# A change to a kernel

A Trainium2 kernel in raw Bass. Each change is traced through the code before it is run; then its result is given, and at the end why.

## The inputs

From the reference program:

~~~python
D_MODEL = 1024
BATCH = 1
SEQ = 128
DEPTH = 2
DEC_BATCH = 1
DEC_SEQ = 512
PAST_LEN = 128
GRID_W = 64
N_EVEN = (DEPTH + 1) // 2
N_ODD = DEPTH // 2
A_DIM = D_MODEL // 2
A_GROUPS = 4
A_GROUP_DIM = A_DIM // A_GROUPS
CHUNK = 128
B_DIM = D_MODEL // 2
B_CONV = 31
C_DIM = D_MODEL // 2
C_HEAD_DIM = 64
C_HEADS = C_DIM // C_HEAD_DIM
DECAY_LORA = 64
ICLR_LORA = 64
GATE_LORA = 128
GN_EPS = 64e-5
HEAD_DIM = 64
D_HEADS = (D_MODEL // 2) // HEAD_DIM
D_KV_HEADS = 2
D_Q_DIM = D_HEADS * HEAD_DIM
D_KV_DIM = D_KV_HEADS * HEAD_DIM
ROPE_AXIS_DIM = HEAD_DIM // 2
ROPE_THETA = 10000.0
Q_BLOCK = 128
D_FF = 2816
FFN_CONV = 3
EPS = 1e-6
kernel_name = 'hybrid_dit_gmlp_conformer_rwkv7_gqa_step'
~~~

The reference program's inputs, by name, type and shape:

~~~text
x_prompt: float32 [1, 128, 1024]
x_sample: float32 [1, 512, 1024]
cache_k: float32 [1, 1, 128, 2, 64]
cache_v: float32 [1, 1, 128, 2, 64]
state_wkv_fwd: float32 [1, 1, 8, 64, 64]
state_wkv_bwd: float32 [1, 1, 8, 64, 64]
c: float32 [1, 1024]
c_ctx: float32 [1024]
mod_w: float32 [2, 1024, 6144]
mod_b: float32 [2, 6144]
norm1_g: float32 [2, 1024]
norm2_g: float32 [2, 1024]
w_out: float32 [2, 1024, 1024]
ffn_up: float32 [2, 1024, 5632]
ffn_conv_w: float32 [2, 3, 5632]
ffn_conv_b: float32 [2, 5632]
ffn_down: float32 [2, 2816, 1024]
final_g: float32 [1024]
ab_w_in: float32 [1, 1024, 2048]
a_vnorm_g: float32 [1, 512]
a_vnorm_b: float32 [1, 512]
a_ws: float32 [1, 4, 128, 128]
a_bs: float32 [1, 4, 128]
b_conv_w: float32 [1, 31, 512]
b_conv_b: float32 [1, 512]
b_norm_g: float32 [1, 512]
cd_w_in: float32 [1, 1024, 2304]
c_mu_rkv: float32 [1, 3, 512]
c_mu_wag: float32 [1, 3, 1024]
c_w0: float32 [1, 2, 512]
c_w1: float32 [1, 2, 1024, 64]
c_w2: float32 [1, 2, 64, 512]
c_a0: float32 [1, 2, 512]
c_a1: float32 [1, 2, 1024, 64]
c_a2: float32 [1, 2, 64, 512]
c_g1: float32 [1, 1024, 128]
c_g2: float32 [1, 128, 512]
c_k_k: float32 [1, 512]
c_k_a: float32 [1, 512]
c_r_k: float32 [1, 8, 64]
c_ln_g: float32 [1, 512]
c_ln_b: float32 [1, 512]
d_q_g: float32 [1, 64]
d_k_g: float32 [1, 64]
~~~

## The kernel

This version passes the check below. Parts that the changes do not touch are left out, as marked.

~~~python
from contextlib import ExitStack
import itertools
import numpy as np
import concourse.bass as bass
from concourse import mybir
from concourse.alu_op_type import AluOpType as ALU
F32 = mybir.dt.float32
F32R = mybir.dt.float32r
ACT = mybir.ActivationFunctionType
AX = mybir.AxisListType
P = 128
D = 1024
KD = D // P
CTX, LAT = 128, 512
T = CTX + LAT
NT = T // P
HALF = T // 2
DEPTH = 2
AD = 512
KA = AD // P
# ... lines 21 to 25 left out
KF = FF // P
# ... lines 27 to 40 left out
CUTS = [(0, CTX, 0), (CTX, HALF, 1), (HALF, T, 1)]
GROUPS = [(0, CTX, 0), (CTX, T, 1)]
PAR = {}
def _fields():
    at = 0
    for name, n in [("norm1", DEPTH * KD), ("norm2", DEPTH * KD), ("final", KD), ("mod_b", DEPTH * 48),
# ... lines 47 to 49 left out
                    ("ln_g", KA), ("ln_b", KA), ("qk_g", KA + 2)]:
# ... lines 51 to 60 left out
        self.eng, self.sem, self.n, self.turn = eng, sem, 0, None
# ... lines 62 to 70 left out
    def wait(self, but=0):
# ... lines 72 to 75 left out
def build(nc, io):
    ctx = ExitStack()
    with ctx:
        def sb(name, shape, dt=F32):
            return ctx.enter_context(nc.sbuf_tensor(name, shape, dt))
        def sem(name):
            return ctx.enter_context(nc.semaphore(name))
# ... lines 83 to 92 left out
        rs = sb("rs", [P, T])
        arena_at = -(-nc.sbuf_base // 32) * 32
        arena = sb("arena", [P, ARENA])
        ps = ctx.enter_context(nc.psum_tensor("ps", [P, 8, 512], F32))
# ... lines 97 to 99 left out
        def pcol(name, n=0):
            return par[:, PAR[name] + n:PAR[name] + n + 1]
# ... lines 102 to 118 left out
        def pair(s):
            return ps[:, 2 * s:2 * s + 2, 0:HALF]
        def cut(s, a, b):
            return ps[:, 2 * s + a // HALF, a % HALF:a % HALF + b - a]
# ... lines 123 to 125 left out
        product = sem("product")
# ... lines 127 to 130 left out
        drained = [sem("drained0"), sem("drained1")]
# ... lines 132 to 142 left out
        def take(pe, base, i, s):
            pe.wait_ge(w_in[s], i * 16 + 16 * (base + 1))
            pe.wait_ge(drained[s], i + base + 1)
        def have(eng, base, i, s):
            eng.wait_ge(product, i * 2 + 2 * base + s + 1)
        def tile_parts(base, s):
            return (d_hi[s], d_lo[s]) if tile_cols[base] == DEEP else (w_hi[s], w_lo[s])
        BY_HALF = ((0, HALF), (HALF, T))
        def product_of_parts(base, s, ks, k_all, hi, lo, halves=BY_HALF):
            wh, wl = tile_parts(base, s)
            for h, (a, b) in enumerate(halves):
                for kk in ks:
                    m = slice(kk * P, (kk + 1) * P)
                    t = slice(a, b)
                    out = ps[:, 2 * s + h, 0:b - a]
                    nc.tensor.matmul(out, wh[:, m], hi[:, kk, t], start=(kk == 0), stop=False)
                    nc.tensor.matmul(out, wh[:, m], lo[:, kk, t], start=False, stop=False)
                    last = nc.tensor.matmul(out, wl[:, m], hi[:, kk, t], start=False, stop=(kk == k_all - 1))
            return last
        def take_parts(pe, base, i, s):
            pe.wait_ge(lo_ready, i * 2 + (2 * split_pairs[base] + s + 1))
            pe.wait_ge(drained[s], i + base + 1)
        def first_product(pe, base, k, hi, lo, chunk, halves=BY_HALF):
            take_parts(pe, base, 0, 0)
            for kk in range(k):
                chunk(kk)
                last = product_of_parts(base, 0, [kk], k, hi, lo, halves)
            last.then_inc(product, 1)
        def project_parts_pe(pe, base, n, k, hi, lo, chunk=None, halves=BY_HALF):
            if chunk:
                first_product(pe, base, k, hi, lo, chunk, halves)
                take_parts(pe, base, 0, 1)
                product_of_parts(base, 1, range(k), k, hi, lo, halves).then_inc(product, 1)
            with pe.Fori(1 if chunk else 0, n // 2) as i:
                for s in range(2):
                    take_parts(pe, base, i, s)
                    product_of_parts(base, s, range(k), k, hi, lo, halves).then_inc(product, 1)
        def tile_hi(act, base, i, s):
            act.wait_ge(w_in[s], i * 16 + 16 * (base + 1))
            if not isinstance(i, int) or 2 * (base + i) + s >= 2:
                act.wait_ge(product, i * 2 + (2 * base + s - 1))
            nc.scalar.activation(tile_parts(base, s)[0][:, :], wslot[:, s, 0:tile_cols[base]], ACT.Copy).then_inc(hi_ready, 1)
# ... lines 185 to 188 left out
        def parts_act(act, base, n, use=None, then=None, st=None, per=0):
            with act.Fori(0, n // 2 - 1) as i:
                if st:
                    st.loop(i, per)
                for s in range(2):
                    tile_hi(act, base, i + 1, s)
# ... lines 195 to 198 left out
            for s in range(2):
                if then is not None:
                    tile_hi(act, then, 0, s)
                if use:
                    use(n // 2 - 1, s)
        def parts_pool(pool, base, n, then=None, use=None):
# ... lines 205 to 233 left out
        XA = 2 + T
        XA_HALVES = ((0, 2 + HALF), (2 + HALF, XA))
        xa_hi, xa_lo = parts("xa_hi", 5120, KD, XA), parts("xa_lo", 31344, KD, XA)
        shift_of = region(31232, 2, 2)
# ... lines 238 to 267 left out
        def mod_pe(pe, *js):
            for j in js:
# ... lines 270 to 273 left out
                for kk in range(2):
                    k = 2 * (j % TURN) + kk
                    for q in range(TURN):
                        last = nc.tensor.matmul(ps[32 * q:32 * q + 32, mod_bank(turn), 0:256], cvec[:, k, :], mod_slot(j)[:, kk, q, :],
                                                start=(k == 0), stop=(k == KD - 1), skip_group_check=True)
                last.then_inc(mod_used, 1)
        def mod_columns_pe(pe, turn):
            pe.wait_ge(mrow_ready, turn + 1)
            for b in range(2):
                last = nc.tensor.transpose(ps[:, mod_bank(turn), 256 + b * P:256 + (b + 1) * P], mrow[:, turn % 2, b * P:(b + 1) * P], ident)
            last.then_inc(mcol_ready, 1)
        def mod_act(act, turn):
# ... lines 286 to 288 left out
            nc.scalar.activation(mrow[:, turn % 2, :], ps[:, mod_bank(turn), 0:256], ACT.Copy).then_inc(mrow_ready, 1)
        def mod_dve(dve, st, turn):
# ... lines 291 to 293 left out
            cols = ps[:, mod_bank(turn), 256:512].rearrange("p (b q w) -> p q b w", b=2, q=TURN)
            bias = par[:, PAR["mod_b"] + 48 * layer + KD * i:PAR["mod_b"] + 48 * layer + KD * (i + 1)]
            for v in range(2):
                st(nc.vector.tensor_tensor(mod[:, KD * i:KD * (i + 1), v].rearrange("p (q b) -> p q b", q=TURN), cols[:, :, :, v],
                                           bias.rearrange("p (q b) -> p q b", q=TURN), ALU.add))
# ... lines 299 to 306 left out
            dve.sem_inc(mod_done, 1)
# ... lines 308 to 313 left out
        def square_act(act, o, a):
            return nc.scalar.activation(o, a, ACT.Square)
        def root_act(act, turn, n, eps):
            warm(act, ACT.Sqrt)
            act.wait_ge(sum_ready, turn + 1)
            nc.scalar.activation(rs[:, :].rearrange("p (a b) -> p a b", a=2), pair(2), ACT.Sqrt, bias=eps_c[:, eps:eps + 1],
                                 scale=1.0 / (n * P)).then_inc(root_ready, 1)
# ... lines 321 to 323 left out
        def square_of_x(act, base, i, s, turn):
            act.wait_ge(drained[s], i + (base + 2))
            act.wait_ge(x_added, i * 2 + ((KD - 1) * turn + s + 1))
            nc.scalar.activation(x_sqs[turn][:, s, :], x[:, i * 2 + s, :], ACT.Square).then_inc(x_squared, 1)
# ... lines 328 to 347 left out
        def sum_of_x(pe, turn):
            pe.wait_ge(x_added, (KD - 1) * (turn + 1) + 2)
            for h in range(2):
                nc.tensor.matmul(ps[:, 4 + h, 0:HALF], ones, x_sums[turn][:, h * HALF:(h + 1) * HALF], start=True, stop=False)
            pe.wait_ge(x_squared, KD * (turn + 1))
            for h in range(2):
                last = nc.tensor.matmul(ps[:, 4 + h, 0:HALF], ones, x_sqs[turn][:, 1, h * HALF:(h + 1) * HALF], start=False, stop=True)
# ... lines 355 to 357 left out
        def xa_hi_of(act, stage, k):
            layer, n = XA_OF[stage]
            mod, amul = mods[layer], amuls[layer]
            nc.scalar.activation(xa_hi[:, k, 0:2], mod[:, k + 3 * KD * n, :], ACT.Copy)
            for a, b, v in GROUPS:
                last = nc.scalar.activation(xa_hi[:, k, 2 + a:2 + b], x[:, k, a:b], ACT.Identity, scale=amul[:, n, k, v:v + 1])
            last.then_inc(xa_hi_ready, 1)
        def xa_lo_of(dve, stage, k):
# ... lines 366 to 368 left out
            nc.vector.tensor_tensor(xa_lo[:, k, 0:2], mod[:, k + 3 * KD * n, :], xa_hi[:, k, 0:2], ALU.subtract)
            for a, b, v in GROUPS:
                last = nc.vector.scalar_tensor_tensor(
                    out=xa_lo[:, k, 2 + a:2 + b], in0=x[:, k, a:b], scalar=amul[:, n, k, v:v + 1],
                    in1=xa_hi[:, k, 2 + a:2 + b], op0=ALU.mult, op1=ALU.subtract)
# ... lines 374 to 380 left out
        def last_product_pe(pe, base, k, hi, lo, turn, chunk, with_sum=True):
            def tile(i, s):
                take_parts(pe, base, i, s)
                product_of_parts(base, s, range(k), k, hi, lo).then_inc(product, 1)
# ... lines 385 to 391 left out
        def rms_pe(pe, before, n):
            for k in range(n):
                pe.wait_ge(sq_ready, before + k + 1)
                for hh in range(2):
                    last = nc.tensor.matmul(ps[:, 4 + hh, 0:HALF], ones, sq[:, k, hh * HALF:(hh + 1) * HALF],
                                            start=(k == 0), stop=(k == n - 1))
            last.then_inc(sum_ready, 1)
        def rms_dve(dve, st, turn):
            dve.wait_ge(root_ready, turn + 1)
            st(nc.vector.reciprocal(rs[:, :], rs[:, :]))
# ... lines 402 to 406 left out
        def adaln_act(act, turn, n, hi):
            mod, amul = mods[turn], amuls[turn]
            for k in range(KD):
                if k in BY_ACT:
                    at = len(BY_ACT) * turn + BY_ACT.index(k) + 1
                    act.wait_ge(xn_ready, at)
                    for a, b, v in GROUPS:
                        last = nc.scalar.activation(h[:, k, a:b], h[:, k, a:b], ACT.Identity, scale=amul[:, n, k, v:v + 1],
                                                    bias=mod[:, 3 * KD * n + k, v:v + 1])
# ... lines 416 to 438 left out
        def normed_dve(dve, st, k):
            ins = nc.vector.tensor_tensor(h[:, k, :], x[:, k, :], rs[:, :], ALU.mult)
# ... lines 441 to 455 left out
        def residual_of(dve, base, at, i, s):
            mod = mods[0 if base < cd["qk"] else 1]
            have(dve, base, i, s)
# ... lines 459 to 462 left out
            last.then_inc(drained[s], 1)
# ... lines 464 to 478 left out
        def ab_sp(sp):
            def tile(n):
                if n >= 2:
                    if n - 2 < GLU_TILES:
                        sp.wait_ge(lo_ready, n - 1)
                    elif n - 2 < GLU_TILES + U_TILES:
                        sp.wait_ge(product, n - 1)
                    else:
                        sp.wait_ge(lo_ready, n - 1 - U_TILES)
                src = io["ab_w"][n] if n < GLU_TILES + U_TILES else io["w_out"][n - GLU_TILES - U_TILES]
                sp.dma_start(wslot[:, n % 2, 0:NARROW], src).then_inc(w_in[n % 2], 16)
# ... lines 490 to 526 left out
        def ab_pe(pe):
            def products(base, i, s):
                take_parts(pe, base, i, s)
                product_of_parts(base, s, range(KD), KD, h_hi, h_lo).then_inc(product, 1)
# ... lines 531 to 535 left out
            def v_tile(t):
                if t >= 2:
                    pe.wait_ge(vtm_ready, t - 1)
                for k in range(KD):
                    last = nc.tensor.matmul(ps[:, 4 + t % 2, :], h[:, k, t * P:(t + 1) * P], vw[:, k, :],
                                            start=(k == 0), stop=(k == KD - 1))
                last.then_inc(v_made, 1)
            def u_tile(n):
# ... lines 544 to 546 left out
                for hh in range(2):
                    for k in range(KD):
                        last = nc.tensor.matmul(ps[:, 2 * s + hh, 0:HALF], w[:, k, :], h[:, k, hh * HALF:(hh + 1) * HALF],
                                                start=(k == 0), stop=(k == KD - 1))
                last.then_inc(product, 1)
            def mix(g):
                pe.wait_ge(drained[g % 2], ab["out"] + 1)
                if g >= 2:
                    pe.wait_ge(mix_used, g - 1)
                for t in range(NT):
                    at = mix_bank(g) * 512 + t * P
                    last = nc.tensor.matmul(ps[:, at // 512, at % 512:at % 512 + P], vtm[:, t, g * P:(g + 1) * P],
                                            wsT[:, g, :], start=True, stop=True)
                last.then_inc(mix_ready, 1)
            def out_part(n, ks, wait_for):
                take_parts(pe, ab["out"], 0, n)
                for kk in ks:
                    if wait_for:
                        chunk_of_ycat(pe, 0)(kk)
                    last = product_of_parts(ab["out"], n, [kk], KD, y_hi, y_lo)
                if KD - 1 in ks:
                    last.then_inc(product, 1)
            def out_tile(n):
                take_parts(pe, ab["out"], n // 2, n % 2)
                product_of_parts(ab["out"], n % 2, range(KD), KD, y_hi, y_lo).then_inc(product, 1)
# ... lines 572 to 578 left out
            for g in range(4):
                last = nc.tensor.matmul(ps[:, 5, g * P:(g + 1) * P], vrow[:, g * P:(g + 1) * P], wsT[:, g, :], start=True, stop=True)
# ... lines 581 to 619 left out
        def ab_act(act, st):
            glu = ab["glu"]
            def gate_of_glu(i):
                have(act, glu, i, 0)
                act.wait_ge(sg_used, i + 1)
                nc.scalar.activation(sg.rearrange("p (a b) -> p a b", a=2), pair(0), ACT.Sigmoid).then_inc(sg_ready, 1)
                act.wait_ge(sg_ready, i + 1)
                act.sem_inc(drained[0], 1)
            def gelu_of_v(t):
                act.wait_ge(v_made, t + 1)
                nc.scalar.activation(vtm[:, t, :], ps[:, 4 + t % 2, :], ACT.Gelu_apprx_tanh).then_inc(vtm_ready, 1)
            def gelu_of_u(n):
                i, s = n // 2, n % 2
                have(act, ab["u"], i, s)
                nc.scalar.activation(u[:, n, :].rearrange("p (a b) -> p a b", a=2), pair(s),
                                     ACT.Gelu_apprx_tanh).then_inc(drained[s], 1)
            def squares_of_conv(pair):
                act.wait_ge(conv_ready, pair + 1)
                for k in (2 * pair, 2 * pair + 1):
# ... lines 639 to 642 left out
            for i in range(GLU_TILES // 2):
                if i < GLU_TILES // 2 - 1:
                    tile_hi(act, glu, i + 1, 0)
                gate_of_glu(i)
                if i < GLU_TILES // 2 - 1:
                    tile_hi(act, glu, i + 1, 1)
# ... lines 649 to 659 left out
            nc.scalar.activation(lnmv[:, :, 1], lnmv[:, :, 1], ACT.Sqrt, bias=eps_c[:, 0:1]).then_inc(std_ready, 1)
# ... lines 661 to 664 left out
            for s in range(2):
                tile_hi(act, ab["out"], 0, s)
# ... lines 667 to 672 left out
            for k in range(KA):
                act.wait_ge(yn_ready, k + 1)
                nc.scalar.activation(ycat[:, KA + k, :], ycat[:, KA + k, :], ACT.Silu,
                                     scale=pcol("b_norm", k)).then_inc(yb_ready, 1)
                act.wait_ge(yb_ready, k + 1)
                nc.scalar.activation(y_hi[:, KA + k, :], ycat[:, KA + k, :], ACT.Copy).then_inc(src_hi, 1)
            for n in range(KD):
                i, s = n // 2, n % 2
                if n < KD - 2:
                    tile_hi(act, ab["out"], i + 1, s)
                else:
                    tile_hi(act, ffn[0, 0, "up"], 0, s)
# ... lines 685 to 690 left out
        def ab_dve(dve, st):
            dve.sem_inc(sg_used, 1)
            def gated(i):
                have(dve, ab["glu"], i, 1)
# ... lines 695 to 700 left out
                dve.sem_inc(drained[1], 1)
                dve.sem_inc(sg_used, 1)
            def first_tap(k):
                st(nc.vector.tensor_scalar(conv[:, k, :], glu[:, k, 0:CONV], pcol("b_w", k), pcol("b_b", k), ALU.mult, ALU.add))
# ... lines 705 to 734 left out
            have(dve, ab["glu"], 3, 0)
# ... lines 736 to 741 left out
            nc.vector.tensor_tensor(bsg.rearrange("p g q -> p (g q)"), ps[:, 5, :], bsg.rearrange("p g q -> p (g q)"),
# ... lines 743 to 751 left out
            dve.sem_inc(conv_ready, 1)
# ... lines 753 to 760 left out
            dve.sem_inc(var_ready, 1)
# ... lines 762 to 772 left out
            dve.sem_inc(conv_ready, 1)
            dve.wait_ge(bs_ready, 1)
            for g in range(4):
                dve.wait_ge(mix_ready, g + 1)
                mixed = ps[:, mix_bank(g):mix_bank(g) + 2, :].rearrange("p a b -> p (a b)")[:, 0:T].rearrange("p (t q) -> p t q", q=P)
                st(nc.vector.scalar_tensor_tensor(out=ycat[:, g, :].rearrange("p (t q) -> p t q", q=P), in0=mixed,
                                                  scalar=pcol("v_norm", g), in1=bsg[:, g, :].unsqueeze(1).to_broadcast([P, NT, P]),
                                                  op0=ALU.mult, op1=ALU.add))
                st.wait()
                dve.sem_inc(mix_used, 1)
                dve.wait_ge(drained[g % 2], ab["u"] + g // 2 + 2)
# ... lines 784 to 789 left out
            for k in range(KA):
                for a, b, v in GROUPS:
                    last = nc.vector.tensor_tensor(ycat[:, KA + k, a:b], conv[:, k, a + PAD * v:b + PAD * v], rs[:, a:b], ALU.mult)
# ... lines 793 to 814 left out
        def after_ffn_half(layer, half):
            return ffn[layer, 1, "up"] if half == 0 else cd["qk"] if layer == 0 else None
        def ffn_pe(pe, layer):
            for half in range(2):
                project_parts_pe(pe, ffn[layer, half, "up"], 2 * KH, KD, xa_hi, xa_lo,
                                 chunk=chunk_of_xa(pe, 2 * layer) if half == 0 else None, halves=XA_HALVES)
# ... lines 821 to 827 left out
        def ffn_act(act, st, layer):
            warm(act, ACT.Silu)
            for half in range(2):
                base, n0 = ffn[layer, half, "up"], KF * layer + KH * half
                cw, cb = PAR["conv_w"] + 6 * KF * layer + KH * half, PAR["conv_b"] + 2 * KF * layer + KH * half
                def use(i, s):
                    act.wait_ge(drained[s], i + (base + 2))
                    for a, b, v in GROUPS:
                        last = nc.scalar.activation(up[:, s, 1 + a + v:1 + b + v], up[:, s, 1 + a + v:1 + b + v], ACT.Identity,
                                                    bias=shift_of[:, s, v:v + 1])
                    st(last)
                    st.wait()
                    nc.scalar.activation(yv[:, s, :], up[:, s, 1:FFU - 1], ACT.Identity,
                                         scale=par[:, bass.ds(i + (cw + 2 * KF + s * KF), 1)],
                                         bias=par[:, bass.ds(i + (cb + s * KF), 1)]).then_inc(mid_ready, 1)
# ... lines 843 to 858 left out
        def ffn_dve(dve, st, layer):
            if layer == 0:
                dve.sem_inc(hid_ready, 1)
                dve.sem_inc(hid_parts, 1)
            for half in range(2):
# ... lines 864 to 868 left out
                if half == 1:
                    dve.wait_ge(product, 2 * ffn[layer, 0, "down"] + KD)
                with dve.Fori(0, KH) as i:
                    st.loop(i, 2)
                    for s in range(2):
                        have(dve, up_base, i, s)
                        nc.vector.tensor_copy(shift_of[:, s, :], ps[:, 2 * s, 0:2])
                        for a, b, v in CUTS:
                            at = 2 if a < HALF else -HALF
                            last = nc.vector.tensor_tensor(up[:, s, 1 + a + v:1 + b + v], ps[:, 2 * s + a // HALF, at + a:at + b],
                                                           rs[:, a:b], ALU.mult)
                        last.then_inc(drained[s], 1)
# ... lines 881 to 901 left out
                    residual_dve(dve, ffn[layer, half, "down"], 5 * KD)
        def ffn_parts_pool(pool, layer):
            for half in range(2):
                n0 = KF * layer + KH * half
                def low_of_hid(i):
                    pool.wait_ge(hid_split, i + (n0 + 1))
                    pool.tensor_tensor(hid_lo[:, i, :], hid, hid_hi[:, i, :], ALU.subtract).then_inc(hid_parts, 1)
                parts_pool(pool, ffn[layer, half, "up"], 2 * KH, then=ffn[layer, half, "down"], use=low_of_hid)
                if half == 0:
                    parts_pool(pool, ffn[layer, half, "down"], KD, then=after_ffn_half(layer, half))
                else:
                    last_parts_pool(pool, ffn[layer, half, "down"], KD, 2 * layer + 1, after_ffn_half(layer, half))
        def ffn_pool(pool, layer):
            for at in (0, 1 + CTX, FFU - 1):
                pool.memset(up[:, :, at:at + 1], 0.0).then_inc(pads_of_up, 1)
        rkvq = region(5120, 18, T)
# ... lines 918 to 923 stand in the diff
        prob = region(26880, 4, T)
        probT = region(29440, 2, NT, P)
        vd = region(30720, NT, P)
        cv = region(31360, P)
        ck = region(31488, 2, 2, P)
        ksq = [region(33920 + n * T, T) for n in range(2)]
        rope = region(34944, 2, LAT)
        rtmp = region(35968, LAT)
        shifted = region(37120, 2, FFU)
        srow = region(38406, 4, 3)
        rstd = region(38418, HEADS * NT)
        keep_mu, half_mu = region(38458, 3 * KA), region(38470, 3 * KA)
        bias_half = region(38482, 2, 2 * KA)
        krs = [ycat1[:, n, :] for n in range(KA)]
        kk = region(12800, KA, T)
        bacc = wslot[:, 0, NARROW:NARROW + T]
        wbuf, abuf = region(36480, T), region(37120, T)
        gbuf = wslot[:, 0, NARROW + T:NARROW + 2 * T]
        masks_0 = wslot[:, 0, NARROW + 2 * T:NARROW + 2 * T + MASKS_0]
        masks_1 = wslot[:, 1, NARROW + 3 * T + 32:NARROW + 3 * T + 32 + MASKS_1]
        e2buf, kdbuf = (wslot[:, 1, NARROW + T + 32 + n * T:NARROW + 2 * T + 32 + n * T] for n in range(2))
        mask01 = wslot[:, 1, NARROW:NARROW + T]
        cd = {}
        QK_TILES, RKV_TILES = 6, 12
        QK_OF = (KA, KA + 1, 0, 1, 2, 3)
        RKV_OF = (4, 5, 6, 7, 0, 1, 2, 3, 8, 9, 10, 11)
# ... lines 950 to 956 stand in the diff
            sem("s_ready"), sem("max_ready"), sem("e_ready"), sem("p_ready"), sem("pT_ready"), sem("pTs_ready"))
        o_ready, o_used = sem("o_ready"), sem("o_used")
        def cd_tiles():
            cd["qk"] = stream(io["cd_w"], 0, QK_TILES, NARROW, split=True)
            cd["lora"] = stream(io["cd_w"], 6, 4, KD * P)
            cd["rkv"] = stream(io["cd_w"], 10, RKV_TILES, NARROW, split=True)
            cd["out"] = stream(io["w_out"], KD, KD, NARROW, split=True)
        def halves_of(a):
            return a.rearrange("p (a b) -> p a b", a=2)
        def head_sums(pe, src, to):
            for hh in range(2):
                last = nc.tensor.matmul(ps[:, 2 * to + hh, 0:HALF], head_ones, src[:, hh * HALF:(hh + 1) * HALF],
                                        start=True, stop=True)
            return last
        def cd_pe(pe):
            base = cd["qk"]
# ... lines 973 to 982 stand in the diff
                pe.wait_ge(hroot_ready, 1)
                for t in range(NT):
                    at = 2 * (NT * q + t)
                    last = nc.tensor.matmul(ps[:, 4, at:at + 2], hsq[q % 2][:, t * P:(t + 1) * P], head_ones[:, 0:P:HD],
                                            start=True, stop=True)
                last.then_inc(hsum_ready, 1)
            def turned(j):
                if j < 2:
                    pe.wait_ge(qn_ready, j + 1)
# ... lines 992 to 997 stand in the diff
                i, s = m // 2, m % 2
                take(pe, cd["lora"], i, s)
                w = wslot[:, s, 0:KD * P].rearrange("p (k m) -> p k m", k=KD)
                for k in range(KD):
                    pe.wait_ge(xmix_ready, KD * m + k + 1)
                    for hh in range(2):
                        last = nc.tensor.matmul(ps[:, 2 * s + hh, 0:HALF], w[:, k, :], xring[k][:, hh * HALF:(hh + 1) * HALF],
                                                start=(k == 0), stop=(k == KD - 1))
                    if k < KD - 1:
                        last.then_inc(xmix_used, 1)
                last.then_inc(product, 1)
            def values():
                pe.wait_ge(hroot_ready, 3)
                pe.wait_ge(w_in[1], 16 * (cd["lora"] + 2))
                w = wslot[:, 1, 0:KD * P].rearrange("p (k m) -> p k m", k=KD)
                for t in range(NT):
                    for k in range(KD):
                        last = nc.tensor.matmul(ps[:, 4 + t // 4, t % 4 * P:(t % 4 + 1) * P], h[:, k, t * P:(t + 1) * P],
                                                w[:, k, :], start=(k == 0), stop=(k == KD - 1))
# ... lines 1017 to 1033 stand in the diff
            query_sums(2)
            query_sums(3)
            turned(0)
            turned(1)
            lora(0)
            turned(2)
            turned(3)
            lora(1)
            turned(4)
            turned(5)
            lora(2)
            values()
        def cd_act(act):
# ... lines 1047 to 1058 stand in the diff
                for a, b, v in GROUPS:
                    last = nc.scalar.activation(h[:, k, a:b], h[:, k, a:b], ACT.Identity, bias=mod[:, k, v:v + 1])
                last.then_inc(h_act, 1)
                act.wait_ge(h_act, len(BY_ACT) + k + 1)
                nc.scalar.activation(h1_hi[:, k, :], h[:, k, :], ACT.Copy).then_inc(src_hi, 1)
            def evict(j):
                i, s = j // 2, j % 2
                have(act, base, i, s)
# ... lines 1067 to 1073 stand in the diff
            def lora(m, dst, f):
                i, s = m // 2, m % 2
                have(act, cd["lora"], i, s)
                nc.scalar.activation(halves_of(dst), pair(s), f).then_inc(drained[s], 1)
            tile_hi(act, base, 1, 0)
            for k in range(KD):
                shifted_h(k)
                if k == 5:
# ... lines 1082 to 1095 stand in the diff
            nc.scalar.activation(rstd, ps[:, 4, 0:HEADS * NT], ACT.Sqrt, bias=eps_c[:, 4:5]).then_inc(hroot_ready, 1)
            lora(0, lw, ACT.Tanh)
            lora(1, la, ACT.Copy)
            lora(2, lg, ACT.Sigmoid)
            tile_hi(act, cd["rkv"], 0, 0)
            have(act, cd["lora"], 1, 1)
            nc.scalar.activation(vd.rearrange("p t m -> p (t m)"),
                                 ps[:, 4:6, :].rearrange("p a b -> p (a b)")[:, 0:T], ACT.Copy).then_inc(vd_ready, 1)
            tile_hi(act, cd["rkv"], 0, 1)
            act.wait_ge(qn_ready, 2)
            act.dma_start(io["new_k"], qk[0:HD, KA:KA + 2, 0:CTX]).then_inc(out_done, 16)
            act.wait_ge(vd_ready, 1)
            act.dma_start(io["new_v"], vd[:, 0, :]).then_inc(out_done, 16)
        def shift_sum(eng, st, out, a):
            n = a.shape[1]
            st(eng.tensor_tensor(out[:, :, 1:T - 1], a[:, :, 0:T - 2], a[:, :, 2:T], ALU.add))
            st.wait()
# ... lines 1113 to 1116 left out
        def cd_dve(dve, st):
            def mixed(m, name):
                for k in range(KD):
                    if m and k < KD - 1:
                        dve.wait_ge(xmix_used, (KD - 1) * (m - 1) + k + 1)
                    elif m:
                        dve.wait_ge(product, 2 * cd["lora"] + m)
                    nc.vector.scalar_tensor_tensor(out=xring[k], in0=dh[:, k, :], scalar=pcol(name, k), in1=h[:, k, :],
                                                   op0=ALU.mult, op1=ALU.add).then_inc(xmix_ready, 1)
            def key_norm(j):
                n, r = QK_OF[j], hrs[j]
                dve.wait_ge(hroot_ready, j + 1)
                st(nc.vector.reciprocal(r, r))
                st.wait()
                nc.vector.scalar_tensor_tensor(out=qk[:, n, :], in0=qk[:, n, :], scalar=pcol("qk_g", n), in1=r,
                                               op0=ALU.mult, op1=ALU.mult).then_inc(qn_ready, 1)
            def rotate(j):
                a = qk[:, QK_OF[j], CTX:T]
                if j:
                    dve.wait_ge(roped, j)
                dve.wait_ge(perm_ready, j + 1)
                st(nc.vector.tensor_tensor(a, a, rope[:, 0, :], ALU.mult))
                nc.vector.tensor_tensor(rtmp, ps[:, 6 + j % 2, 0:LAT], rope[:, 1, :], ALU.mult).then_inc(perm_read, 1)
                st.wait()
                dve.wait_ge(perm_read, j + 1)
                nc.vector.tensor_tensor(a, a, rtmp, ALU.add).then_inc(roped, 1)
            def scaled_h(k):
                for a, b, v in GROUPS:
                    last = nc.vector.scalar_tensor_tensor(out=h[:, k, a:b], in0=x[:, k, a:b], scalar=amuls[1][:, 0, k, v:v + 1],
# ... lines 1146 to 1163 stand in the diff
            for n, name in enumerate(("w0", "a0")):
                last = nc.vector.tensor_scalar(bias_half[:, n, :], par[:, PAR[name]:PAR[name] + 2 * KA], 0.5, None, ALU.mult)
            last.then_inc(mu_ready, 1)
            shift_sum(dve, st, dh, h)
            st(nc.vector.scalar_tensor_tensor(out=dh[:, :, :], in0=dh[:, :, :], scalar=0.5, in1=h[:, :, :], op0=ALU.mult,
                                              op1=ALU.subtract))
            st.wait()
            mixed(0, "mu_w")
            key_norm(0)
            key_norm(1)
            dve.wait_ge(loaded, 16 * (LOADS + 3))
            rotate(0)
            rotate(1)
            mixed(1, "mu_a")
            rotate(2)
            rotate(3)
# ... lines 1180 to 1185 left out
        def cd_pool(pool):
            tile_lo(pool, cd["qk"], 1, 0)
            source_lo(pool, "pool", 2 * KD, h, h1_hi, h1_lo, range(BY_POOL))
            tile_lo(pool, cd["qk"], 1, 1)
# ... lines 1190 to 1192 left out
            for j in range(4, QK_TILES):
                tile_lo(pool, cd["qk"], j // 2, j % 2)
            for j in range(RKV_TILES):
                tile_lo(pool, cd["rkv"], j // 2, j % 2)
# ... lines 1197 to 1199 left out
            pool.wait_ge(product, 2 * cd["rkv"] + RKV_TILES)
# ... lines 1201 to 1209 left out
        def middle(n, a, b):
            return ps[:, first_bank(n) + 1, a:b]
        def view(n, e):
            b = first_bank(n)
            if n % NT == 0:
                return ps[:, b + 2 * e, 0:P]
            return ps[:, b + e:b + e + 2, :].rearrange("p a b -> p (a b)")[:, 3 * P * e:3 * P * e + T]
# ... lines 1217 to 1225 left out
        def attn_pe(pe):
            base = cd["rkv"]
            wait = Waits(pe)
            def slot_is_free(j):
                pe.wait_ge(drained[(j - 1) % 2], base + (j - 1) // 2 + 2 if j else base + 1)
            def half_tile(j, hh):
# ... lines 1232 to 1238 left out
                out = ps[:, hh, 0:HALF]
                t = slice(hh * HALF, (hh + 1) * HALF)
# ... lines 1241 to 1245 left out
                if hh == 1:
                    last.then_inc(product, 1)
            def half(n):
                half_tile(n // 2, n % 2)
            def key_sums(m):
                slot_is_free(m + 2)
                pe.wait_ge(ksq_ready, m + 1)
                head_sums(pe, ksq[m % 2], 0).then_inc(ksum_ready, 1)
            def score(n):
# ... lines 1255 to 1259 left out
                if n == 0:
                    pe.wait_ge(vd_ready, 1)
                    pe.wait_ge(drained[0], base + 1)
                    pe.wait_ge(drained[1], base + 1)
# ... lines 1264 to 1267 left out
                q = qk[:, blk, t * P:(t + 1) * P]
                keys = slice(0, CTX) if t == 0 else slice(CTX, T)
                for e in range(2):
                    last = nc.tensor.matmul(ps[:, b + 2 * e, 0:keys.stop - keys.start], q[rows[e], :], qk[rows[e], KA + g, keys],
# ... lines 1272 to 1300 left out
            for n in range(PAIRS):
# ... lines 1302 to 1304 left out
                if n in SUM_AT:
                    key_sums(SUM_AT[n])
# ... lines 1307 to 1319 left out
        def attn_act(act):
            base = cd["rkv"]
            def evict(j):
                i, s = j // 2, j % 2
                m = RKV_OF[j]
                have(act, base, i, s)
                if j >= 2:
                    act.wait_ge(tap_done, j - 1)
                for a, b, v in CUTS:
                    nc.scalar.activation(shifted[:, s, 1 + a + v:1 + b + v], cut(0, a, b), ACT.Copy)
                nc.scalar.activation(halves_of(rkv[:, m, :]), pair(0), ACT.Identity, scale=keep_mu[:, m:m + 1]).then_inc(drained[s], 1)
                if j + 2 < RKV_TILES:
                    tile_hi(act, base, i + 1, s)
            def expo(n):
# ... lines 1334 to 1336 left out
                for e in range(2):
                    slot, w = prob_slot(n, e), P if n % NT == 0 else T
                    nc.scalar.activation(prob[:, slot, 0:w], view(n, e), ACT.Exp, bias=srow[:, slot, 0:1],
                                         scale=rstd[:, 2 * n + e:2 * n + e + 1], accum_out=srow[:, slot, 1:2]).then_inc(e_ready, 1)
# ... lines 1341 to 1348 left out
            def key_square(m):
# ... lines 1350 to 1352 left out
                nc.scalar.activation(ksq[m % 2], rkv[:, KA + m, :], ACT.Square, scale=pcol("k_k", m)).then_inc(ksq_ready, 1)
            def key_root(m):
                act.wait_ge(ksum_ready, m + 1)
                nc.scalar.activation(halves_of(krs[m]), pair(0), ACT.Sqrt, bias=eps_c[:, 2:3]).then_inc(kroot_ready, 1)
                warm(act, ACT.Exp)
# ... lines 1358 to 1362 left out
            evict(0)
            for n in range(PAIRS):
                if n and n % 2 == 0 and n <= TILES_END + 1:
                    evict(complete(n - 1))
                if n in (1, 3, 5, 7):
                    key_square(n // 2)
                if n in SUM_AT:
                    key_root(SUM_AT[n])
                if n in EXTRAS:
                    evict(complete(n) - 1)
# ... lines 1373 to 1384 left out
        def attn_dve(dve, st):
            base = cd["rkv"]
            ahead = UnitStart(dve, st, Waits(dve))
            def taps(j):
                s, m = j % 2, RKV_OF[j]
                dve.wait_ge(drained[s], base + j // 2 + 2)
# ... lines 1391 to 1423 left out
            def key_root(m, begin):
                dve.wait_ge(kroot_ready, m + 1)
                for part in range(begin, begin + 2):
                    a = krs[m][:, part * (T // 4):(part + 1) * (T // 4)]
                    st(nc.vector.reciprocal(a, a))
            biggest(0)
            for n in range(PAIRS):
# ... lines 1431 to 1440 left out
                if 3 <= n < 3 + 2 * KA:
                    key_root((n - 3) // 2, 2 * ((n - 3) % 2))
# ... lines 1443 to 1458 left out
        def kk_norm_dve(dve, st, n):
            st(nc.vector.scalar_tensor_tensor(out=kk[:, n, :], in0=rkv[:, KA + n, :], scalar=pcol("k_k", n), in1=krs[n],
# ... lines 1461 to 1514 left out
        A, R, I, K, B = range(5)
# ... lines 1516 to 1536 left out
        def bank_of(key, w, chunks):
            return ps[:, entry[key][3] % RING, 0:w * chunks].rearrange("p (c m) -> p c m", m=w)
# ... lines 1539 to 1546 left out
        def half_bank(key):
            return ps[:, entry[key][3] % RING, 0:HALF]
        def by_chunk(bank):
            return bank.rearrange("p (c m) -> p c m", m=C)
        N_banks = [by_chunk(ps[:, 4 + g, 0:HALF]) for g in range(2)]
        W_banks = [by_chunk(ps[:, 6 + g, 0:HALF]) for g in range(2)]
        both_W = ps[:, 6:8, 0:HALF]
        def half(a, g):
            return a[:, g * HALF:(g + 1) * HALF]
# ... lines 1556 to 1736 left out
        def take_act(wait, key, out, src, f=ACT.Copy, **how):
            wait(filled, entry[key][0] + 1)
            nc.scalar.activation(out, src, f, **how).then_inc(emptied["act"], 1)
        def decay_and_rate_act(wait, n, which):
            o, d = UNITS[n + 1]
            i, dst = (0, wbuf) if which == "decay" else (1, abuf)
            for g in range(2):
                take_act(wait, (n, which, g), half(dst, g), half_bank((n, which, g)), ACT.Tanh, scale=0.5,
                         bias=bias_half[:, i, KA * d + o:KA * d + o + 1])
        def exp_of(wait, n, part):
# ... lines 1747 to 1752 left out
            if part == 1:
                nc.scalar.activation(e2buf, gbuf, ACT.Exp, scale=-1.0).then_inc(exp_ready, 1)
            if part == 2:
                nc.scalar.activation(gbuf, gbuf, ACT.Exp).then_inc(exp_ready, 1)
        def scan_act(act):
# ... lines 1758 to 1769 left out
            def tail_square(n, p):
                wait(emptied["dve"], entry[n, "mean", 1][2])
                nc.scalar.activation(rkv[:, p, :], ycat1[:, p, :], ACT.Square).then_inc(tail_sq, 1)
            def tail_root(n):
                for g in range(2):
                    take_bank((n, "var", g), half(rs, g), half_bank((n, "var", g)), ACT.Sqrt, bias=eps_c[:, 1:2], scale=1.0 / HD)
            def unit(n):
# ... lines 1777 to 1780 left out
                if d == 1:
                    wait(y_made, n)
                    nc.scalar.activation(halves_of(ycat1[:, o, :]), both_W, ACT.Copy).then_inc(y_read, 1)
# ... lines 1784 to 1800 left out
                for g, (a, b) in enumerate(PAIRED):
                    key = (n, "AE", g)
                    take_bank(key, flat(AE)[:, a:b, :], paired_bank(key), scale=-1.0)
# ... lines 1804 to 1807 left out
        class UnitStart:
# ... lines 1809 to 1826 left out
            def keys_part(self, n):
# ... lines 1828 to 1831 left out
                st(nc.vector.tensor_scalar(kdbuf, abuf, 1.0, pcol("k_a", o), ALU.subtract, ALU.mult))
                st(nc.vector.tensor_tensor(abuf, kk[:, o, :], abuf, ALU.mult))
            def keys_done(self, n):
# ... lines 1835 to 1841 left out
                ins = nc.vector.scalar_tensor_tensor(out=bonus, in0=kdbuf, scalar=pcol("r_k", o), in1=rkv[:, o, :],
# ... lines 1843 to 1859 left out
        def scan_dve(dve, st):
# ... lines 1861 to 1884 left out
            def y_add(n):
                o = UNITS[n][0]
                y = halves_of(ycat1[:, o, :])
# ... lines 1888 to 1903 left out
            def tail_root(n, part):
                wait(emptied["act"], entry[n, "var", 1][2])
                a = rs[:, part * (T // 4):(part + 1) * (T // 4)]
                st(nc.vector.reciprocal(a, a))
            def tail_norm(n, p):
# ... lines 1909 to 1911 left out
                st(nc.vector.tensor_tensor(y, y, rs[:, :], ALU.mult))
            def tail_affine(p):
                y = ycat1[:, p, :]
                st.wait()
                st(nc.vector.tensor_scalar(y, y, pcol("ln_g", p), pcol("ln_b", p), ALU.mult, ALU.add))
# ... lines 1917 to 2039 left out
        def final_dve(dve, st, turn):
            rms_dve(dve, st, turn)
            for k in range(KD):
                nc.vector.scalar_tensor_tensor(out=h[:, k, :], in0=x[:, k, :], scalar=pcol("final", k), in1=rs[:, :],
# ... lines 2044 to 2046 left out
        def _(sp):
# ... lines 2048 to 2055 left out
            for dram, first, n, cols, split in tiles[3:]:
                def free(i, s, split, cols):
                    if split and cols <= DEEP:
                        sp.wait_ge(lo_ready, i * 2 + (2 * parts_at + s - 1))
                    else:
                        sp.wait_ge(product, i * 2 + (2 * at + s - 1))
# ... lines 2062 to 2071 left out
        def _(pe):
            pe.sem_inc(drained[0], 1)
            pe.sem_inc(drained[1], 1)
# ... lines 2075 to 2086 left out
            last_product_pe(pe, cd["out"], KD, y1_hi, y1_lo, 2, chunk_of_ycat(pe, 1), with_sum=False)
# ... lines 2088 to 2090 left out
        def _(act):
# ... lines 2092 to 2101 left out
            tile_hi(act, ab["glu"], 0, 0)
# ... lines 2103 to 2105 left out
            tile_hi(act, ab["glu"], 0, 1)
# ... lines 2107 to 2114 left out
            tile_hi(act, cd["out"], 0, 0)
            source_hi(act, ycat1, y1_hi, range(KD))
            tile_hi(act, cd["out"], 0, 1)
            act.wait_ge(mod_done, 12)
            def square_and_xa(i, s):
                square_of_x(act, cd["out"], i, s, 2)
                xa_hi_of(act, 2, i * 2 + s)
            parts_act(act, cd["out"], KD, then=ffn[1, 0, "up"], use=square_and_xa)
# ... lines 2123 to 2131 left out
        def _(dve):
# ... lines 2133 to 2153 left out
            with dve.Fori(0, KD // 2) as i:
                for s in range(2):
                    residual_of(dve, cd["out"], 2 * KD, i, s)
# ... lines 2157 to 2162 left out
        def _(pool):
            st = Steps(pool, pool_step)
            pool.sem_inc(x_added, 2)
# ... lines 2166 to 2176 left out
            for s in range(2):
                tile_lo(pool, cd["out"], 0, s)
            last_parts_pool(pool, cd["out"], KD, 2, ffn[1, 0, "up"])
# ... lines 2180 to 2234 left out
def layout(a):
# ... lines 2236 to 2238 left out
    fields = {
# ... lines 2240 to 2247 left out
        "qk_g": np.concatenate([np.tile(a["d_q_g"][0], 2 * KA), np.tile(a["d_k_g"][0], 4)]),
# ... lines 2249 to 2295 left out
~~~

## The check

Each version is built for the chip and then run in the instruction-level simulator with its race detector on. The run must end, and the outputs must be finite and agree with the reference within bounds. A version can fail by a data race, a semaphore race, a deadlock, NaN or inf, wrong values, a read of memory that it has not written, or a refusal by the build. The simulator fills memory that was never written with NaN and refuses most reads of bytes that still belong to an earlier tile. The race detector takes semaphore waits and drains, with what follows from them, as order. Queue order serves between TensorE's matmuls and transposes, except in the row-tile case below; on another engine it does not order a compute instruction's write after an earlier compute instruction's read, whatever the distance. It also counts as data races, when nothing orders them, two engines on one PSUM bank and 32-partition quadrant, reads included; two matmuls from different row tiles of one tiling mode into one bank and quadrant; and two Pool instructions in which different Q7 cores both read or both write the same 16 partitions, the cores being counted from each operand's start partition. A wait on an engine's compute instruction covers its earlier compute instructions. Most reads of SBUF or PSUM bytes last written under another tensor's name are refused, padding included.

## Change 1, to the kernel above

~~~diff
--- before.py
+++ after.py
@@ -918,6 +918,7 @@
         rkv, qk = rkvq[:, 0:12, :], rkvq[:, 12:18, :]
         dh = region(5120, KD, T)
         hsq, hrs = ([region(at + n * T, T) for n in range(2)] for at in (11520, 10240))
+        hrs = hrs[::-1]
         ycat1 = region(0, KD, T)
         xring = [region(26880 + n * T, T) for n in range(6)] + [region(33920, T), region(36480, T)]
         lw, la, lg = region(32000, T), region(32640, T), region(33280, T)
@@ -950,7 +951,7 @@
         xmix_ready, xmix_used, vd_ready = sem("xmix_ready"), sem("xmix_used"), sem("vd_ready")
         hsum_ready, hroot_ready, qn_ready, perm_ready, perm_read, roped = (
             sem("hsum_ready"), sem("hroot_ready"), sem("qn_ready"), sem("perm_ready"), sem("perm_read"), sem("roped"))
-        key_ready, keys_squared = sem("key_ready"), sem("keys_squared")
+        key_ready, keys_squared, query_scaled = sem("key_ready"), sem("keys_squared"), sem("query_scaled")
         mu_ready, pad_ready, tap_done = sem("mu_ready"), sem("pad_ready"), sem("tap_done")
         ksq_ready, ksum_ready, kroot_ready = sem("ksq_ready"), sem("ksum_ready"), sem("kroot_ready")
         s_ready, max_ready, e_ready, p_ready, pT_ready, pTs_ready = (
@@ -973,10 +974,13 @@
             def tile(j):
                 take_parts(pe, base, j // 2, j % 2)
                 product_of_parts(base, j % 2, range(KD), KD, h1_hi, h1_lo).then_inc(product, 1)
+            def xa_tile(j):
+                take_parts(pe, base, j // 2, j % 2)
+                product_of_parts(base, j % 2, range(KD), KD, xa_hi, xa_lo, XA_HALVES).then_inc(product, 1)
             def squared(j):
-                pe.wait_ge(drained[j % 2], base + j // 2 + 2)
+                pe.wait_ge(keys_squared, j + 1)
             def key_sums(j):
-                pe.wait_ge(keys_squared, j + 1)
+                squared(j)
                 head_sums(pe, hsq[j], 2 + j).then_inc(hsum_ready, 1)
             def query_sums(q):
                 squared(2 + q)
@@ -992,6 +996,8 @@
                     pe.wait_ge(hroot_ready, 2)
                 else:
                     pe.wait_ge(perm_read, j - 1)
+                    if j < 4:
+                        pe.wait_ge(query_scaled, j - 1)
                 nc.tensor.matmul(ps[:, 6 + j % 2, 0:LAT], const[:, 3 * P:4 * P], qk[:, QK_OF[j], CTX:T], start=True,
                                  stop=True).then_inc(perm_ready, 1)
             def lora(m):
@@ -1017,17 +1023,16 @@
                 last.then_inc(product, 1)
                 pe.sem_inc(drained[1], 1)
             first_product(pe, base, KD, xa_hi, xa_lo, chunk_of_xa(pe, 1), XA_HALVES)
-            take_parts(pe, base, 0, 1)
-            product_of_parts(base, 1, range(KD), KD, xa_hi, xa_lo, XA_HALVES).then_inc(product, 1)
-            take_parts(pe, base, 1, 0)
+            xa_tile(1)
+            xa_tile(2)
+            key_sums(0)
+            xa_tile(3)
+            key_sums(1)
+            take_parts(pe, base, 2, 0)
             for kk in range(KD):
                 chunk_of_h(pe, 1)(kk)
                 last = product_of_parts(base, 0, [kk], KD, h1_hi, h1_lo)
             last.then_inc(product, 1)
-            key_sums(0)
-            tile(3)
-            key_sums(1)
-            tile(4)
             query_sums(0)
             tile(5)
             query_sums(1)
@@ -1047,12 +1052,17 @@
             base = cd["qk"]
             def shifted_key(j):
                 n = QK_OF[j]
-                act.wait_ge(drained[j], base + 2)
+                act.wait_ge(drained[j % 2], base + j // 2 + 2)
                 for a, b, v in GROUPS:
-                    last = nc.scalar.activation(qk[:, n, a:b], qk[:, n, a:b], ACT.Identity, bias=shift_of[:, j, v:v + 1])
+                    last = nc.scalar.activation(qk[:, n, a:b], qk[:, n, a:b], ACT.Identity, bias=shift_of[:, j % 2, v:v + 1])
                 last.then_inc(key_ready, 1)
                 act.wait_ge(key_ready, j + 1)
-                nc.scalar.activation(hsq[j], qk[:, n, :], ACT.Square).then_inc(keys_squared, 1)
+                if j >= 2:
+                    act.wait_ge(hsum_ready, j - 1)
+                nc.scalar.activation(hsq[j % 2], qk[:, n, :], ACT.Square).then_inc(keys_squared, 1)
+                if j >= 2:
+                    act.wait_ge(keys_squared, j + 1)
+                    nc.scalar.activation(qk[:, n, :], qk[:, n, :], ACT.Identity, scale=pcol("qk_g", n)).then_inc(query_scaled, 1)
             def shifted_h(k):
                 mod = mods[1]
                 act.wait_ge(xn_ready, len(BY_ACT) + k + 1)
@@ -1067,7 +1077,9 @@
                 n = QK_OF[j]
                 nc.scalar.activation(halves_of(qk[:, n, :]), pair(s), ACT.Identity, scale=pcol("qk_g", n))
                 act.wait_ge(hsum_ready, j - 1)
-                nc.scalar.activation(halves_of(hsq[s]), pair(s), ACT.Square).then_inc(drained[s], 1)
+                nc.scalar.activation(halves_of(hsq[s]), pair(s), ACT.Square).then_inc(keys_squared, 1)
+                act.wait_ge(keys_squared, j + 1)
+                act.sem_inc(drained[s], 1)
             def key_root(j):
                 act.wait_ge(hsum_ready, j + 1)
                 nc.scalar.activation(halves_of(hrs[j]), pair(2 + j), ACT.Sqrt, bias=eps_c[:, 0:1], scale=1.0 / HD).then_inc(hroot_ready, 1)
@@ -1082,14 +1094,14 @@
                     tile_hi(act, base, 1, 1)
             shifted_key(0)
             shifted_key(1)
+            tile_hi(act, base, 2, 0)
+            key_root(0)
+            shifted_key(2)
+            tile_hi(act, base, 2, 1)
+            key_root(1)
+            shifted_key(3)
             for name, dst in (("rope", rope), ("cache_k", ck), ("cache_v", cv)):
                 act.dma_start(dst, io[name]).then_inc(loaded, 16)
-            key_root(0)
-            evict(2)
-            tile_hi(act, base, 2, 0)
-            key_root(1)
-            evict(3)
-            tile_hi(act, base, 2, 1)
             evict(4)
             evict(5)
             act.wait_ge(hsum_ready, QK_TILES)
@@ -1146,18 +1158,22 @@
                                                           in1=rs[:, a:b], op0=ALU.mult, op1=ALU.mult)
                 last.then_inc(xn_ready, 1)
             def scaled_key(j):
-                have(dve, cd["qk"], 0, j)
-                nc.vector.tensor_copy(shift_of[:, j, :], ps[:, 2 * j, 0:2])
+                i, s = j // 2, j % 2
+                have(dve, cd["qk"], i, s)
+                if i:
+                    dve.wait_ge(key_ready, j - 1)
+                nc.vector.tensor_copy(shift_of[:, s, :], ps[:, 2 * s, 0:2])
                 for a, b, v in CUTS:
                     at = 2 if a < HALF else -HALF
-                    last = nc.vector.tensor_tensor(qk[:, QK_OF[j], a:b], ps[:, 2 * j + a // HALF, at + a:at + b], rs[:, a:b], ALU.mult)
-                last.then_inc(drained[j], 1)
+                    last = nc.vector.tensor_tensor(qk[:, QK_OF[j], a:b], ps[:, 2 * s + a // HALF, at + a:at + b], rs[:, a:b], ALU.mult)
+                last.then_inc(drained[s], 1)
             for k in range(KD):
                 scaled_h(k)
-                if k == 1:
-                    scaled_key(0)
+                if k in (1, 5):
+                    scaled_key(k // 4)
             source_lo(dve, "dve", 2 * KD, h, h1_hi, h1_lo, range(BY_POOL, KD))
-            scaled_key(1)
+            scaled_key(2)
+            scaled_key(3)
             mu = par[:, PAR["mu_r"]:PAR["mu_r"] + 3 * KA]
             nc.vector.tensor_scalar(keep_mu, mu, -1.0, 1.0, ALU.mult, ALU.add)
             nc.vector.tensor_scalar(half_mu, mu, 0.5, None, ALU.mult)
~~~

### Trace

1. The diff, hunk by hunk.
- `hrs = hrs[::-1]`: hrs[0] moves to 10880, hrs[1] to 10240 (640 words each).
- New semaphore `query_scaled`.
- PE: `xa_tile`; `squared` waits on `keys_squared` in place of `drained`; `key_sums` calls it.
- `turned(2)`, `turned(3)` gain a wait on `query_scaled`.
- PE order: tiles 0 to 3 from xa, key sums after tiles 2 and 3, tile 4 from h1 by chunks.
- ACT: `shifted_key` covers j=0..3, with a scale by `qk_g` for j>=2.
- ACT: `evict` counts `keys_squared`, then `drained[s]`.
- ACT order: `evict(2)`, `evict(3)` removed, `tile_hi(2, *)` and the DMAs moved.
- DVE: `scaled_key` for j=0..3, at k=1, k=5 and twice after `source_lo`.

2. Values. Can a query tile be built the way a key tile is? `QK_OF` is (4, 5, 0, 1, 2, 3), so j=2,3 are qk blocks 0 and 1. DVE forms ps·rs, and ACT adds the shift product from `shift_of` per group. `hsq` takes the square of that, and only then is it scaled by `pcol("qk_g", n)`. The old `evict` also squared unscaled PSUM and scaled qk by `qk_g`. The operations agree, and `xa_tile` passes its arguments in the order of `product_of_parts`, `halves` last.

3. PSUM shapes. `XA_HALVES` gives 322 columns in bank 2s and 320 in bank 2s+1, both below 512. The shifts lie at `ps[:, 2 * s, 0:2]`; `at = 2` in the first half and -320 in the second line up with tokens 0..319 and 320..639. `k // 4` gives 0 at k=1 and 1 at k=5.

4. Does xa now outlive something that overwrites it? xa_hi spans 5120 + 8·642 = 10256, if its elements are words; xa_lo then spans 31344..36480, ending exactly where xring[7] starts. The last 16 words of xa_hi meet the region at 10240, now hrs[1]. `key_root(0)` writes 10880, clear of it. `key_root(1)` waits `hsum_ready` 2, set by `key_sums(1)`, which PE issues after `xa_tile(3)`; a wait on that instruction covers the earlier ones. The reversal is thus what keeps `key_root(0)` off the bytes that tile 3 reads.

5. Other writers over xa. dh is 5120..10240, and xring[6] is at 33920: DVE writes both after `scaled_key(3)`, whose `have` waits for tile 3's product. The rope DMA (34944..35968), ck and cv lie inside xa_lo. ACT issues them after `shifted_key(3)`, which waited `drained[1]` >= base+3, a count DVE gives after tile 3. Ordered by a chain of semaphores in each case.

6. h1 addresses are left out. Old `evict(2)` wrote qk block 0 while h1 tiles were still to come, so qk blocks 0 and 1 cannot share bytes with h1. hsq was likewise written before the later h1 tiles. Whether h1 shares bytes with xa is not printed; the gap 16640..26880 between qk and xring is exactly two times 5120 words, which fits h1_hi and h1_lo, and nothing printed points to an overlap.

7. `shift_of` reuse. `scaled_key(2)` waits `key_ready` >= 1, so `shifted_key(0)` has read slot 0; j=3 waits 2. The write precedes the DVE instruction that carries `drained[s]`, and ACT waits on that. vd (30720..31360) covers `shift_of` (31232), but ACT writes vd after its own wait on `key_ready` 4. That closes the same-engine write after read.

8. `drained` counts. Before tile (i, s) the value needed is base+i+1. Tiles 0 and 2 bring drained[0] to base+2 and base+3 through DVE, and tile 4 to base+4 through ACT. `shifted_key(2)` waits base+1+2 = base+3. The lora take needs (base+3)+1 = base+4, met by `evict(4)`. ACT's increment follows tile 4's product, which PE began after seeing base+3, so the two incrementers are ordered.

9. hsq reuse. `shifted_key(2)` waits `hsum_ready` 1 before writing hsq[0], and `shifted_key(3)` waits 2. `evict(4)` waits 3, set by `query_sums(0)`, and `evict(5)` waits 4. On the PE side `squared(2)` needs `keys_squared` 3 and `squared(5)` needs 6; ACT alone increments it, in j order. Each read and each rewrite of hsq has its count.

10. Scaling in place. Square reads qk and then Identity writes it: a write after an earlier read on one ACT queue. `act.wait_ge(keys_squared, j + 1)` stands between them. `turned(2)` waits `query_scaled` 1, `turned(3)` waits 2. For j=4,5 the PSUM eviction into qk precedes the instruction that carries `keys_squared`, and PE has waited for 5 and 6 in `query_sums(2)` and `query_sums(3)`. DVE's `rotate` follows PE through `perm_ready`.

11. The removed wait in `squared`. `drained` had also told PE that ACT had read the slot. Tiles into slots still wait `drained` in `take_parts`, and `query_sums` writes bank 4, guarded by `hroot_ready` 1, after `key_root(0)` read banks 4 and 5. `key_sums(1)` uses banks 6 and 7, and `turned(0)` waits `hroot_ready` 2. No two engines meet on a bank.

12. Deadlock, run by hand.
- Tile 2 needs drained[0] = base+2 (`scaled_key(0)` at k=1) and its low part: `tile_hi(1, 0)` waits product 2·base+1, tile 0.
- `scaled_key(1)` at k=5 waits tile 1, which depends on nothing later in DVE.
- `tile_hi(1, 1)` at k=5 in ACT waits tile 1. `key_sums(0)` waits `shifted_key(0)`, after the h loop, which also needs DVE's `scaled_h`.
- `tile_hi(2, 0)` waits tile 2, issued before `key_sums(0)`.
- `key_root(0)` waits sum 1. `shifted_key(2)` waits `scaled_key(2)`, which needs tile 2 and `key_ready` 1.
- `tile_hi(2, 1)` waits tile 3, needing drained[1] = base+2, Pool's `tile_lo(1, 1)` and, ahead of it on PE, `key_sums(0)`, whose `shifted_key(0)` ACT has already issued.
- `key_root(1)` needs `keys_squared` 2, already given. `shifted_key(3)` needs tile 3 and `key_ready` 2.
- Tile 4 needs drained[0] = base+3 and all h chunks. `evict(4)` then needs `hsum_ready` 3, from `query_sums(0)` on `keys_squared` 3. Tile 5 and `evict(5)` repeat this with 4.
- `rotate(0)` needs the DMAs, issued before `evict(4)`.
No cycle appears, and the `tile_hi` order stays (1,0), (1,1), (2,0), (2,1).

13. Operand legality: the new ACT scale is a [P, 1] column of par and all outputs are in SBUF. DVE takes one PSUM input and rs from SBUF, as the Trainium skill's PSUM page allows (at most one tensor input from PSUM).

14. Weighing. No fault was found. The riskiest access is `key_root(1)` writing 10240 over the tail of xa_hi, closed by `act.wait_ge(hsum_ready, j + 1)` with `key_sums(1)` behind `xa_tile(3)`. What remains is the unprinted placement of h1. The forecast is a pass.

Verdict before the run: it passes the check (chance of passing: 86 in 100).

### Result

The version passed the check. It also gave the right result on a Trainium2 chip.

## Why change 1 passed

A near version failed with a data race:

~~~text
RaceCondition: Single-core race (core 0)
READ(xa_hi_59) without proper synchronization with prior op WRITE(arena) which is Activation instruction #434, but this READ is only synchronized with Activation instructions through #429.
Prior Instruction I-10970 : ACT Activation wait:S[hsum_ready]>=1 out=[dt.float32@arena_set+10240:[[38528, 128], [1, 640]]] in=[dt.float32@ps_set+2048:[[4096, 128], [512, 2], [1, 320]], dt.float32@eps_c_set:[[24, 128], [1, 1]], 0.015625, 0] func=ActivationFunctionType.Sqrt  update:S[hroot_ready]++1
[cut]
~~~

From that version to this one:

~~~diff
--- before.py
+++ after.py
@@ -919,4 +919,5 @@
         dh = region(5120, KD, T)
         hsq, hrs = ([region(at + n * T, T) for n in range(2)] for at in (11520, 10240))
+        hrs = hrs[::-1]
         ycat1 = region(0, KD, T)
         xring = [region(26880 + n * T, T) for n in range(6)] + [region(33920, T), region(36480, T)]
@@ -996,4 +997,6 @@
                 else:
                     pe.wait_ge(perm_read, j - 1)
+                    if j < 4:
+                        pe.wait_ge(query_scaled, j - 1)
                 nc.tensor.matmul(ps[:, 6 + j % 2, 0:LAT], const[:, 3 * P:4 * P], qk[:, QK_OF[j], CTX:T], start=True,
                                  stop=True).then_inc(perm_ready, 1)
~~~

The easiest place to break is the scratch for the key roots. `xa_hi` starts at 5120 and holds 8·642 = 5136 words, so it ends at 10256, 16 words into the region at 10240. PE now issues `xa_tile(3)` after `key_sums(0)`, while `key_root(0)` needs only `hsum_ready` 1, so ACT may write its root while tile 3 still reads `xa_hi`.

`hrs = hrs[::-1]` puts `hrs[0]` at 10880, clear of those words. `hrs[1]` takes 10240, and `key_root(1)` waits for `hsum_ready` 2, which `key_sums(1)` gives after `xa_tile(3)`.

The near version lacks that line. Its message names an ACT Sqrt waiting `S[hsum_ready]>=1`, writing `arena_set+10240`, 640 words, scale 0.015625 = 1/64, from `ps_set+2048`, which is bank 4: `key_root(0)`. The unordered read is of `xa_hi_59`; the message does not say which matmul, likely the last chunk of tile 3. The rule comes from the check: a write and a read by two engines need a semaphore chain.

Before the change the last xa tile, tile 1, came before `key_sums(0)`, so `hsum_ready` 1 covered it.

The trace in hindsight. The forecast was right, and for the right cause. Step 4 decided it: it found the 16-word overlap (10256 − 10240) and named the reversal as what keeps `key_root(0)` off tile 3's bytes, which is the near version's race. The other counts hold on recount: `drained[0]` base+2, base+3, base+4 in step 8, and the `tile_hi` waits of step 12. 

Step 6 rests on the unprinted addresses of h1; the pass settles that doubt for the simulator, and the chip run gave right values. Step 4's "if its elements are words" is borne out by the message's overlap.

To carry over. When a change moves more readers of a buffer later in one engine's order, add up where that buffer ends and check each scratch region that another engine may write meanwhile, down to an overlap of a few words, against the exact count that its writer waits for.
